# A change to a kernel

A Trainium2 kernel in Tile for eight cores. Each change is traced through the code before it is run; then its result is given, and at the end why.

## The inputs

From the reference program:

~~~python
D_MODEL = 1024
BATCH = 1
SEQ = 512
DEPTH = 1
DEC_BATCH = 1
DEC_SEQ = 1024
PAST_LEN = 128
MIX_DIM = D_MODEL
POOL_WINDOWS = (2, 4, 8, 16)
N_POOL_GROUPS = len(POOL_WINDOWS)
POOL_DIM = MIX_DIM // 2
POOL_GROUP_DIM = POOL_DIM // N_POOL_GROUPS
N_HEADS = 8
QK_NOPE_DIM = 64
QK_ROPE_DIM = 32
V_HEAD_DIM = 64
ATTN_DIM = N_HEADS * V_HEAD_DIM
Q_LORA_RANK = 384
KV_LORA_RANK = 256
ROPE_THETA = 10000.0
Q_BLOCK = 128
IN_PROJ_DIM = POOL_DIM + Q_LORA_RANK + KV_LORA_RANK + QK_ROPE_DIM
N_EXPERTS = 16
CAPACITY_FACTOR = 2
FFN_HIDDEN = 512
LN_EPS = 1e-5
RMS_EPS = 1e-6
DEEPNORM_ALPHA = (2.0 * DEPTH) ** 0.25
DEEPNORM_BETA = (8.0 * DEPTH) ** -0.25
kernel_name = "hybrid_pool_mla_expert_choice_encoder"
_drawn_inputs = setup_float32
def setup_float32(seed: int = 0) -> dict:
    key = jax.random.key(0)
    ks = jax.random.split(key, 24)
    f32 = jnp.float32
    L = DEPTH
    def nrm(k, shape, scale):
        return jax.random.normal(k, shape, f32) * scale
    return {
        "x_prompt": jax.random.normal(ks[0], (BATCH, SEQ, D_MODEL), f32),
        "x_sample": jax.random.normal(ks[1], (DEC_BATCH, DEC_SEQ, D_MODEL), f32),
        "ln_in_g": 1.0 + nrm(ks[2], (D_MODEL,), 0.02),
        "ln_in_b": nrm(ks[3], (D_MODEL,), 0.02),
        "w_in": nrm(ks[4], (L, D_MODEL, IN_PROJ_DIM), D_MODEL ** -0.5),
        "w_pool": nrm(ks[5], (L, N_POOL_GROUPS, POOL_GROUP_DIM, POOL_GROUP_DIM), POOL_GROUP_DIM ** -0.5),
        "pool_scale": 1.0 + nrm(ks[6], (L, POOL_DIM), 0.1),
        "q_norm_g": 1.0 + nrm(ks[7], (L, Q_LORA_RANK), 0.02),
        "w_uq": nrm(ks[8], (L, Q_LORA_RANK, N_HEADS * (QK_NOPE_DIM + QK_ROPE_DIM)), Q_LORA_RANK ** -0.5),
        "kv_norm_g": 1.0 + nrm(ks[9], (L, KV_LORA_RANK), 0.02),
        "w_ukv": nrm(ks[10], (L, KV_LORA_RANK, N_HEADS * (QK_NOPE_DIM + V_HEAD_DIM)), KV_LORA_RANK ** -0.5),
        "w_o": nrm(ks[11], (L, MIX_DIM, D_MODEL), MIX_DIM ** -0.5 * DEEPNORM_BETA),
        "ln1_g": 1.0 + nrm(ks[12], (L, D_MODEL), 0.02),
        "ln1_b": nrm(ks[13], (L, D_MODEL), 0.02),
        "w_router": nrm(ks[14], (L, D_MODEL, N_EXPERTS), D_MODEL ** -0.5),
        "w_gate": nrm(ks[15], (L, N_EXPERTS, D_MODEL, FFN_HIDDEN), D_MODEL ** -0.5),
        "w_up": nrm(ks[16], (L, N_EXPERTS, D_MODEL, FFN_HIDDEN), D_MODEL ** -0.5),
        "w_down": nrm(ks[17], (L, N_EXPERTS, FFN_HIDDEN, D_MODEL), FFN_HIDDEN ** -0.5 * DEEPNORM_BETA),
        "ln2_g": 1.0 + nrm(ks[18], (L, D_MODEL), 0.02),
        "ln2_b": nrm(ks[19], (L, D_MODEL), 0.02),
    }
def setup_float32(seed=0):
    import zlib
    import numpy as np
    out = dict(_drawn_inputs(seed))
    spreads = {}
    factors = {'ln_in_b': 2.879,
     'q_norm_g': 8.0,
     'kv_norm_g': 8.0,
     'ln2_g': 24.351,
     'ln2_b': 23.88,
     'pool_scale': 4.472,
     'ln1_g': 2.677,
     'ln1_b': 3.73}
    for name, (base, spread) in spreads.items():
        noise = np.random.default_rng([zlib.crc32(name.encode()), seed]).standard_normal(out[name].shape)
        drawn = base * np.exp(spread * noise) if base else spread * noise
        out[name] = __import__('jax').numpy.asarray(drawn.astype(out[name].dtype))
    for name, factor in factors.items():
        out[name] = (out[name] * factor).astype(out[name].dtype)
    return out
def setup_inputs():
    return {k: jnp.asarray(v).astype(jnp.bfloat16) for k, v in setup_float32(0).items()}
~~~

## The kernel

This version passes the check below. Parts that the changes do not touch are left out, as marked.

~~~python
import contextlib
import numpy as np
import concourse.bass as bass
from concourse import mybir
from concourse.libnrt import PhysicalAddress, get_dma_mask_from_physical, logical_to_physical_core_id
F32 = mybir.dt.float32
F16 = mybir.dt.float16
BF = mybir.dt.bfloat16
ALU = mybir.AluOpType
AF = mybir.ActivationFunctionType
AX = mybir.AxisListType
ALPHA = 2.0 ** 0.25
GROUPS = [list(range(8))]
CORE = ("core_a", "core_b", "hbm")
def input_shard_spec():
    return {
        "w_gate": (None, CORE, None, None),
        "w_up": (None, CORE, None, None),
        "w_down": (None, CORE, None, None),
    }
def _tables():
    inv = 1.0 / (10000.0 ** (np.arange(0, 32, 2, dtype=np.float64) / 32))
    rope = np.zeros((8, 128, 2, 192), np.float32)
    aux = np.ones((8, 4 * 192 + 222), np.float32)
    for p in range(8):
# ... lines 26 to 28 left out
        rope[p, :, 0] = np.tile(np.cos(ang), (8, 1))
        rope[p, :, 1] = np.tile(np.sin(ang), (8, 1))
# ... lines 31 to 43 left out
def on_act(nt, e, i):
    return e == 1
def route(arm, logical):
    r = logical % 8
    src, root = (PhysicalAddress.from_phys(logical_to_physical_core_id(c, arm.node_id_4), node_id=arm.node_id_4)
                 for c in (logical, logical - r))
    return r, root, get_dma_mask_from_physical(src.phys, root.phys)
def kernel(tc, ins, outs):
# ... lines 52 to 72 left out
    x1d = {"s": nc.dram_tensor("x1d_s", (8, 128, 1024), F16, kind="Internal"),
           "p": nc.dram_tensor("x1d_p", (8, 64, 1024), F16, kind="Internal")}
# ... lines 75 to 78 left out
    with contextlib.ExitStack() as ctx:
        W = ctx.enter_context(tc.sbuf_pool(name="W", bufs=1))
        A = ctx.enter_context(tc.sbuf_pool(name="A", bufs=1))
        T = ctx.enter_context(tc.sbuf_pool(name="T", bufs=2))
        cEA, cE1, cE2, cL, cG, cTP = (contextlib.ExitStack() for _ in range(6))
        EA = cEA.enter_context(tc.sbuf_pool(name="EA", bufs=1))
# ... lines 85 to 87 left out
        psum = {}
        def banks(nm, nbig, nsmall, nx=0):
            cps.close()
            kw = {"reuse_waits": "tile"} if psum else {}
            if nx < 0:
                psum["b"] = cps.enter_context(tc.psum_pool(name="PB" + nm, bufs=nbig, **kw))
                nbig = 0
            if nx > 1:
                psum["y"] = cps.enter_context(tc.psum_pool(name="PY" + nm, bufs=nx, **kw))
            if nx > 0:
                psum["x"] = cps.enter_context(tc.psum_pool(name="PX" + nm, bufs=1, **kw))
            psum["s"] = cps.enter_context(tc.psum_pool(name="PS" + nm, bufs=nsmall, **kw))
            if nbig:
                psum["b"] = cps.enter_context(tc.psum_pool(name="PB" + nm, bufs=nbig, **kw))
        def big(nm="big"):
            return psum["b"].tile([128, 1024], F32, tag="big", name=nm)
        def small(nm="small", dt=F32, n=512):
            return psum["s"].tile([128, n], dt, tag="small", name=nm)
        banks("0", 0, 8)
        xs, xp = ins["x_sample"], ins["x_prompt"]
        xA = E1.tile([128, 1024], BF, name="xA")
        xB = E1.tile([94, 1024], BF, name="xB")
        w_in = E1.tile([128, 8, 1184], BF, name="w_in_t")
        wv = ins["w_in"][0].rearrange("(k p) f -> p k f", p=128)
        def percol(nm, k, eng):
            h = ins[nm]
            src = h[:] if len(h.shape) == 1 else h[0, :]
            t = W.tile([128, k], BF, name=nm + "_c")
            eng.dma_start(out=t[:], in_=src.rearrange("(r p) -> p r", p=128))
            return t
        def f32(t, k, nm):
            f = W.tile([128, k], F32, name=nm)
            nc.gpsimd.tensor_copy(out=f[:], in_=t[:])
            return f
        ident = W.tile([128, 128], F16, name="ident")
# ... lines 123 to 132 left out
        w_ukv = E1.tile([128, 2, 1024], BF, name="w_ukv_t")
        nc.sync.dma_start(out=w_ukv[:], in_=ins["w_ukv"][0].rearrange("(k p) f -> p k f", p=128))
        rope = E1.tile([128, 2, 192], F32, name="rope")
        nc.sync.dma_start(out=rope[:], in_=rope_d[bass.ds(pid, 1)].rearrange("o p c t -> (o p) c t"))
        nc.sync.dma_start(out=w_in[:, :, 512:896], in_=wv[:, :, 512:896])
        w_uq = E1.tile([128, 3, 768], BF, name="w_uq_t")
        nc.sync.dma_start(out=w_uq[:], in_=ins["w_uq"][0].rearrange("(k p) f -> p k f", p=128))
        nc.sync.dma_start(out=w_in[:, :, 0:512], in_=wv[:, :, 0:512])
        aux = EA.tile([128, 990], F32, name="aux")
        nc.sync.dma_start(out=aux[:], in_=aux_d[bass.ds(pid, 1), :].to_broadcast([128, 990]))
        kidx = W.tile([128, 2], mybir.dt.int32, name="kidx")
        nc.sync.dma_start(out=kidx[:], in_=key_d[bass.ds(pid, 1)].rearrange("o p c -> (o p) c"))
        w_pool = EA.tile([128, 4, 128], BF, name="w_pool_t")
        nc.sync.dma_start(out=w_pool[:], in_=ins["w_pool"][0].rearrange("g c d -> c g d"))
        misct = W.tile([128, 176], F32, name="misct")
        nc.sync.dma_start(out=misct[:], in_=misc_d[:, :])
        sel = W.tile([6, 2, 128], F32, name="sel")
# ... lines 150 to 152 left out
        w_r = W.tile([128, 8, 16], BF, name="w_r_t")
        nc.sync.dma_start(out=w_r[:], in_=ins["w_router"][0].rearrange("(k p) f -> p k f", p=128))
        def bcast(nm, after):
            t = W.tile([128, 1024], BF, name=nm + "_t")
            nc.gpsimd.tensor_copy(out=t[0:1, 0:1], in_=after)
            h = ins[nm]
            src = h[:] if len(h.shape) == 1 else h[0, :]
            nc.sync.dma_start(out=t[:], in_=src.unsqueeze(0).to_broadcast([128, 1024]))
            return t
        tokc = W.tile([128, 8], F16, name="tokc")
        nc.sync.dma_start(out=tokc[:], in_=tok_d[:, :])
        w_o = W.tile([128, 8, 1024], BF, name="w_o_t")
        w_g = W.tile([128, 2, 8, 512], BF, name="w_g_t")
        w_u = W.tile([128, 2, 8, 512], BF, name="w_u_t")
        w_d = W.tile([128, 2, 4, 1024], BF, name="w_d_t")
        iota = misct[:, 0:128]
        onesq = W.tile([128, 128], BF, name="onesq")
        nc.vector.memset(onesq[:], 1.0)
        halves = W.tile([128, 2], BF, name="halves")
        nc.vector.memset(halves[:, 0:1], -1.0)
        nc.vector.memset(halves[:, 1:2], -0.5)
        zer = W.tile([128, 16], F16, name="zer")
        nc.vector.memset(zer[:], 0.0)
        mhalf = W.tile([128, 1], F32, name="mhalf")
        nc.vector.memset(mhalf[:], -0.5)
        warm = W.tile([128, 1], F32, name="warm")
        eps6 = W.tile([128, 1], F32, name="eps6")
        nc.vector.memset(eps6[:], 1e-6)
        eps96 = W.tile([128, 1], F32, name="eps96")
        nc.vector.memset(eps96[:], 96e-6)
        nc.scalar.activation(out=warm[:], in_=eps6[:], func=AF.Sqrt)
        def chunk(src, n, i):
            return src[i][:n] if isinstance(src, list) else src[:n, i * 512:(i + 1) * 512]
        def stats(src, n, eps=1e-5, pin=False):
            st = T.tile([128, 2, 6], F32, tag="st", name="st")
            for i in range(2):
                m = nc.vector.bn_stats(out=st[:n, i], in_=chunk(src, n, i))
                if pin:
                    tc.keep_in_program_order(m)
            mv = T.tile([128, 2], F32, tag="mv", name="mv")
            nc.vector.bn_aggr(out=mv[:n], in_=st[:n].rearrange("p a b -> p (a b)"))
            rs = T.tile([128, 2], F32, tag="rs", name="rs")
# ... lines 195 to 199 left out
        def normalize(dst, src, rs, n):
            nc.scalar.activation(out=dst[:n, 0:512], in_=chunk(src, n, 0), func=AF.Identity,
                                 scale=rs[:n, 0:1], bias=rs[:n, 1:2])
            nc.vector.tensor_scalar(out=dst[:n, 512:1024], in0=chunk(src, n, 1), scalar1=rs[:n, 0:1],
                                    scalar2=rs[:n, 1:2], op0=ALU.mult, op1=ALU.add)
        def affine(i, dst, src, g, b):
            if i % 2:
                nc.vector.tensor_scalar(out=dst, in0=src, scalar1=g, scalar2=b, op0=ALU.mult, op1=ALU.add)
            else:
                nc.scalar.activation(out=dst, in_=src, func=AF.Identity, scale=g, bias=b)
        xnA = E1.tile([128, 1024], F16, name="xnA")
        xnB = E1.tile([128, 1024], F16, name="xnB")
# ... lines 212 to 216 left out
        xT = A.tile([128, 8, 222], F16, name="xT")
        for (src, n, o) in ((xnA, 128, 0), (xnB, 94, 128)):
            ps = [small("pa", F16, 1024) for _ in range(2)]
            for k in range(8):
                nc.tensor.transpose(ps[k % 2][:, k // 2 * 128:k // 2 * 128 + n], src[:n, k * 128:(k + 1) * 128],
# ... lines 222 to 226 left out
        N = 207
        def latent(col, n, gf, nm, post, eps):
            lat = E1.tile([128, n, N], F16, name=nm)
            ps = [small("lat") for _ in range(n)]
            sq = T.tile([128, 3, N], BF, tag="sq", name="sq")
            for m in range(n):
# ... lines 233 to 236 left out
                nc.scalar.activation(out=sq[:, m], in_=p, func=AF.Square)
            pm = small("pm")
            for m in range(n):
                nc.tensor.matmul(pm[:, 0:N], lhsT=onesq[:], rhs=sq[:, m], start=m == 0, stop=m == n - 1)
            rs = T.tile([128, N], F32, tag="rsl", name="rsl")
# ... lines 242 to 247 left out
        q_src = EA.tile([128, 6, 192], F16, name="q_src")
        k_src = EA.tile([128, 6, 192], F16, name="k_src")
        v_src = EA.tile([128, 4, 192], F16, name="v_src")
        def evac(dst, p, i):
            for d, s in ((dst[:, 0:128], p[:, 0:128]), (dst[:, 128:192], p[:, 143:207])):
                if i % 2:
                    nc.vector.tensor_copy(out=d, in_=s)
                else:
                    nc.scalar.copy(out=d, in_=s)
        def rope_pair(dst, p1, p2):
            ca, sa = rope[:, 0], rope[:, 1]
            for (o, a, b_, op) in ((dst[:, 4], p1, p2, ALU.subtract), (dst[:, 5], p2, p1, ALU.add)):
                t1 = T.tile([128, 192], F32, tag="r1", name="r1")
                t2 = T.tile([128, 192], F32, tag="r2", name="r2")
                for (t, p, tb) in ((t1, a, ca), (t2, b_, sa)):
                    nc.vector.tensor_tensor(out=t[:, 0:128], in0=p[:, 0:128], in1=tb[:, 0:128], op=ALU.mult)
                    nc.vector.tensor_tensor(out=t[:, 128:192], in0=p[:, 143:207], in1=tb[:, 128:192], op=ALU.mult)
                nc.gpsimd.tensor_tensor(out=o, in0=t1[:], in1=t2[:], op=op)
        wr2 = E1.tile([128, 8, 2, 128], BF, name="wr2")
        wk2 = E1.tile([128, 2, 8, 128], BF, name="wk2")
        wq2 = E1.tile([128, 3, 6, 128], BF, name="wq2")
# ... lines 269 to 280 left out
        for m in range(2):
            p = small("kr")
            for k in range(8):
                nc.tensor.matmul(p[:, 0:N], lhsT=wr2[:, k, m], rhs=xT[:, k, 0:207], start=k == 0, stop=k == 7)
# ... lines 285 to 288 left out
        for m in range(8):
            p = small("kv")
            for r in range(2):
                nc.tensor.matmul(p[:, 0:N], lhsT=wk2[:, r, m], rhs=latk[:, r], start=r == 0, stop=r == 1)
            evac(k_src[:, m] if m < 4 else v_src[:, m - 4], p, m)
        qT = EA.tile([97, 8, 192], F16, name="qT")
        kT = EA.tile([97, 8, 192], F16, name="kT")
        vT = EA.tile([64, 8, 192], F16, name="vT")
        nc.gpsimd.memset(kT[96:97], 1.0)
        def xchg(pairs, stream, **kw):
            with tc.collective(replica_groups=GROUPS, shared_outs=[d for d, _ in pairs], sems=len(pairs),
                               stream=stream) as cc:
                incs = [cc.remote_dma_broadcast_einops(d, s, remote_sem=sem, **kw)
                        for (d, s), sem in zip(pairs, cc.sems)]
                sent = next(i for i in reversed(nc.cur_bb.bb.instructions) if "RemoteDMABroadcast" in type(i).__name__)
                for (d, s), sem, inc in zip(pairs, cc.sems, incs):
                    cc.wait_inc(sem, inc, acquire=[d])
            return sent
# ... lines 307 to 309 left out
        for m in (4, 5, 0, 1, 2, 3):
            p = small("q")
            for r in range(3):
                nc.tensor.matmul(p[:, 0:N], lhsT=wq2[:, r, m], rhs=latq[:, r], start=r == 0, stop=r == 2)
# ... lines 314 to 321 left out
        for g in range(4):
            p = small("u")
            for k in range(8):
                nc.tensor.matmul(p[:, 0:222], lhsT=w_in[:, k, g * 128:(g + 1) * 128], rhs=xT[:, k, :],
                                 start=k == 0, stop=k == 7)
            u = EA.tile([128, 222], F32, name="u%d" % g)
# ... lines 328 to 332 left out
        def load_expert(t, nm, e, after):
            nc.gpsimd.tensor_copy(out=t[0:1, e, 0, 0:1], in_=after)
            nc.sync.dma_start(out=t[:, e], in_=ins[nm][0, e].rearrange("(k p) f -> p k f", p=128))
# ... lines 336 to 339 left out
        iotaw = W.tile([128, 1024], F16, name="iotaw")
# ... lines 341 to 344 left out
        class Seq:
            pass
        banks("1", 3, 2)
        seqs = {}
        def prepare(nm, n):
            z = seqs[nm] = Seq()
            z.n, z.L, z.nq = n, 8 * n, 8 * n // 128
            if nm == "s":
                z.q, z.k, z.v = (t[:, :, 0:128] for t in (qT, kT, vT))
            else:
                cp = [E2.tile([r, 512], F16, name=x) for (x, r) in (("qp", 97), ("kp", 97), ("vp", 64))]
# ... lines 356 to 359 left out
            z.vA = E2.tile([128, z.nq, 65], F16, name="vA" + nm)
            nc.vector.memset(z.vA[:, :, 64:65], 1.0)
            z.mz = E2.tile([128, z.nq, 97], F16, name="mz" + nm)
            nc.gpsimd.memset(z.mz[:], 0.0)
            z.pT = E2.tile([128, z.nq, z.L], F16, name="pT" + nm)
            p = small("vt", F16, 1024)
            for i in range(z.nq):
                nc.tensor.transpose(p[:, i * 64:(i + 1) * 64], z.v[:, i], ident[0:64, 0:64])
            nc.vector.tensor_copy(out=z.vA[:, :, 0:64], in_=p[:, 0:64 * z.nq].rearrange("p (i d) -> p i d", d=64))
        prepare("s", 128)
        def row_max(z, i):
            p = big("s")
            for c in range(z.L // 512):
                nc.tensor.matmul(p[:, c * 512:(c + 1) * 512], lhsT=z.q[0:96, i],
                                 rhs=z.k[0:96, c * 4:(c + 1) * 4, :], start=True, stop=True)
            nc.vector.tensor_reduce(out=z.mz[:, i, 96:97], in_=p[:, 0:z.L], axis=AX.X, op=ALU.max, negate=True)
            pr = small("mr")
            nc.tensor.matmul(pr[0:97, 0:128], lhsT=z.mz[:, i], rhs=ident[:], start=True, stop=True)
            nc.scalar.copy(out=z.q[96:97, i], in_=pr[96:97, 0:128])
        def probs(z, h, i):
            p = big("st")
            for c in range(2):
                nc.tensor.matmul(p[:, c * 512:(c + 1) * 512], lhsT=z.k[0:97, 2 * i + c],
                                 rhs=z.q[0:97, h * 4:(h + 1) * 4, :], start=True, stop=True)
            nc.scalar.activation(out=z.pT[:, 2 * i:2 * i + 2, h * 512:(h + 1) * 512],
                                 in_=p[:].rearrange("p (c t) -> p c t", c=2), func=AF.Exp)
        def values(nm, lo, hi):
            z = seqs[nm]
            n = z.n
            for s in range(lo, hi):
                for i in range(z.nq):
                    nc.tensor.matmul(z.po[0:n, s * 128:s * 128 + 65], lhsT=z.pT[:, i, s * n:(s + 1) * n],
                                     rhs=z.vA[:, i], start=i == 0, stop=i == z.nq - 1)
            po3 = z.po[0:n].rearrange("p (s d) -> p s d", s=8)
            nc.vector.reciprocal(out=z.rec[:, lo:hi], in_=po3[:, lo:hi, 64])
            nc.vector.tensor_tensor(out=z.o_src[:, lo:hi], in0=po3[:, lo:hi, 0:64],
                                    in1=z.rec[:, lo:hi].unsqueeze(2).to_broadcast([n, hi - lo, 64]), op=ALU.mult)
        pscf = W.tile([128, 4], F32, name="pscf")
        nc.gpsimd.tensor_scalar(out=pscf[:], in0=psc_[:], scalar1=1 / ALPHA, scalar2=1.0, op0=ALU.mult, op1=ALU.mult)
        def pool_project(g):
            p2 = small("pl")
            nc.tensor.matmul(p2[:, 0:192], lhsT=w_pool[:, g], rhs=dbs[g][:], start=True, stop=True)
            nc.scalar.activation(out=mixT[:, g], in_=p2[:, 0:192], func=AF.Copy, scale=pscf[:, g:g + 1])
        S = seqs["s"]
# ... lines 404 to 409 left out
        P = seqs["p"]
        for nm, z in seqs.items():
            z.o_src = E2.tile([z.n, 8, 64], F16, name="o_src" + nm)
            z.rec = E2.tile([z.n, 8], F32, name="rec" + nm)
            z.o_all = A.tile([z.n, 8, 64], F16, name="o_all" + nm)
        mixT = A.tile([128, 4, 192], F16, name="mixT")
        dbs = []
        for g in range(4):
            cur = us[g]
            lo, hi = 1, 222
            for s in range(g + 1):
                nx = EA.tile([128, 222], F32, tag="s%d" % s, name="s%d" % s)
# ... lines 422 to 429 left out
            d = EA.tile([128, 192], F32, tag="d", name="d")
            db = EA.tile([128, 192], F16, name="db%d" % g)
            for (o, a, n) in ((0, 8, 128), (128, 151, 64)):
                nc.gpsimd.tensor_tensor(out=d[:, o:o + n], in0=cur[:, a:a + n],
                                        in1=aux[:, g * 192 + o:g * 192 + o + n], op=ALU.mult)
                nc.gpsimd.tensor_tensor(out=db[:, o:o + n], in0=d[:, o:o + n], in1=us[g][:, a:a + n],
                                        op=ALU.subtract)
            dbs.append(db)
        for i in range(4):
            probs(S, 1, i)
            row_max(P, i)
        g1c, b1c = f32(g1c_, 8, "g1c"), f32(b1c_, 8, "b1c")
        wrg = W.tile([128, 8, 16], F16, name="wrg")
        wrb = W.tile([128, 8, 16], F16, name="wrb")
        for k in range(8):
            nc.gpsimd.tensor_scalar(out=wrg[:, k], in0=w_r[:, k], scalar1=g1c[:, k:k + 1], scalar2=1.0,
                                    op0=ALU.mult, op1=ALU.mult)
            nc.gpsimd.tensor_scalar(out=wrb[:, k], in0=w_r[:, k], scalar1=b1c[:, k:k + 1], scalar2=1.0,
                                    op0=ALU.mult, op1=ALU.mult)
        ones16 = W.tile([128, 128], F16, name="ones16")
        nc.vector.memset(ones16[:], 1.0)
        identb = W.tile([128, 128], BF, name="identb")
        nc.vector.tensor_copy(out=identb[:], in_=ident[:])
        sel16 = W.tile([6, 2, 128], BF, name="sel16")
        nc.vector.tensor_copy(out=sel16[:], in_=sel[:])
        for g in range(4):
            pool_project(g)
        S.po = big("po")
        values("s", 0, 4)
        for i in range(2):
            probs(P, 0, i)
        values("s", 4, 8)
        OA = "R t S d -> S t R d"
        xchg([(S.o_all[:], S.o_src[:])], "os", rearrange=OA)
        P.po = big("po")
        values("p", 0, 8)
        xchg([(P.o_all[:], P.o_src[:])], "op", rearrange=OA)
        for e in range(2):
            load_expert(w_d, "w_down", e, P.o_all[0:1, 0, 0:1])
        cE2.close()
        cEA.close()
        L = cL.enter_context(tc.sbuf_pool(name="L", bufs=1, reuse_waits="tile"))
        banks("2", 0, 8)
        def attn_out(nm):
            z = seqs[nm]
            for c in range(2):
                for j in range(4):
                    m = nc.tensor.matmul(z.pm[c][0:z.n], lhsT=z.aT[:, j], rhs=w_o[:, 4 + j, c * 512:(c + 1) * 512],
                                         start=False, stop=j == 3)
                    if nm == "p":
                        tc.keep_in_program_order(m)
        for (nm, off) in (("s", 0), ("p", 128)):
            z = seqs[nm]
            n = z.n
            z.aT = A.tile([128, 4, n], F16, name="aT" + nm)
            z.pm = pm = [small("mix"), small("mix")]
            for j in range(4):
                for c in range(2):
                    m = nc.tensor.matmul(pm[c][0:n], lhsT=mixT[:, j, off:off + n], rhs=w_o[:, j, c * 512:(c + 1) * 512],
                                         start=j == 0, stop=False)
                    if nm == "p" and j == 0:
                        tc.keep_in_program_order(m)
            xo = 0 if nm == "s" else 143
            for k in range(8):
                nc.tensor.matmul(pm[k // 4][0:n, k % 4 * 128:(k % 4 + 1) * 128], lhsT=xT[:, k, xo:xo + n], rhs=ident[:],
                                 start=False, stop=False)
            p = small("at", F16, 1024)
            of = z.o_all[:].rearrange("t r d -> t (r d)")
            for j in range(4):
                nc.tensor.transpose(p[:, j * 128:j * 128 + n], of[:, j * 128:(j + 1) * 128], ident[0:n, 0:n])
            nc.vector.tensor_scalar(out=z.aT[:], in0=p[:, 0:512].rearrange("p (j t) -> p j t", j=4)[:, :, 0:n],
                                    scalar1=1 / ALPHA, scalar2=None, op0=ALU.mult)
            if nm == "s":
                attn_out("s")
        def one(nm, dt=F32, n=512):
            return psum["x"].tile([128, n], dt, tag="x", name=nm) if "x" in psum else small(nm, dt, n)
        def norm1(nm):
            z = seqs[nm]
            n = z.n
            pm = z.pm
            z.x1 = A.tile([n, 1024], F16, name="x1" + nm)
            normalize(z.x1, pm, stats(pm, n, 1e-5 / ALPHA ** 2, nm == "p"), n)
        def logits(nm):
            z = seqs[nm]
            n = z.n
            x1T = A.tile([128, 8, n], F16, name="x1T" + nm)
            ps = [one("x1t", F16, 1024) for _ in range(2)] if nm == "s" else [one("x1t", F16, 1024)] * 2
            w = 128 if nm == "s" else 64
            for k in range(8):
                o = (k % 4 if nm == "s" else k) * w
                nc.tensor.transpose(ps[k // 4][:, o:o + n], z.x1[:, k * 128:(k + 1) * 128],
                                    ident[0:n, 0:n])
            if nm == "s":
                p3 = [p[:, 0:512].rearrange("p (k t) -> p k t", k=4) for p in ps]
                nc.scalar.copy(out=x1T[:, 0:4], in_=p3[0])
                nc.vector.tensor_copy(out=x1T[:, 4:8], in_=p3[1])
            else:
                nc.scalar.copy(out=x1T[:], in_=ps[0][:, 0:512].rearrange("p (k t) -> p k t", k=8))
            z.pl = pl = one("lg")
            for k in range(8):
                nc.tensor.matmul(pl[0:n, 0:16], lhsT=ones16[:, 0:n], rhs=wrb[:, k], start=k == 0, stop=False)
            for k in range(8):
                nc.tensor.matmul(pl[0:n, 0:16], lhsT=x1T[:, k], rhs=wrg[:, k], start=False, stop=k == 7)
        def keys(nm):
            z = seqs[nm]
            n = z.n
            pl = z.pl
            nmx = T.tile([128, 1], F32, tag="nmx", name="nmx")
            m = nc.vector.tensor_reduce(out=nmx[:n], in_=pl[0:n, 0:16], axis=AX.X, op=ALU.max, negate=True)
            if nm == "p":
                tc.keep_in_program_order(m)
            ex = T.tile([128, 16], F32, tag="ex", name="ex")
            sm = T.tile([128, 1], F32, tag="sm", name="sm")
            nc.scalar.activation(out=ex[:n], in_=pl[0:n, 0:16], func=AF.Exp, bias=nmx[:n], accum_out=sm[:n])
            eng = nc.vector
            od = T.tile([128, 16], F32, tag="od", name="od")
            eng.tensor_scalar(out=od[:n], in0=ex[:n], scalar1=sm[:n], scalar2=-1.0, op0=ALU.subtract, op1=ALU.mult)
            eng.tensor_scalar(out=od[:n], in0=od[:n], scalar1=1e-30, scalar2=None, op0=ALU.max)
            nc.vector.reciprocal(out=od[:n], in_=od[:n])
            eng.tensor_tensor(out=od[:n], in0=od[:n], in1=ex[:n], op=ALU.mult)
            eng.tensor_scalar(out=od[:n], in0=od[:n], scalar1=1e-25, scalar2=None, op0=ALU.max)
            ki = od[:n].bitcast(mybir.dt.int32)
            nc.vector.tensor_scalar(out=ki, in0=ki, scalar1=-1024, scalar2=None, op0=ALU.bitwise_and)
            nc.vector.tensor_tensor(out=ki, in0=ki, in1=kidx[:n, (0 if nm == "s" else 1):(1 if nm == "s" else 2)]
                                    .to_broadcast([n, 16]), op=ALU.bitwise_or)
            parts = T.tile([128, 3, 16], BF, tag="parts", name="parts")
            rem = od
            for c in range(3):
                eng.tensor_copy(out=parts[:n, c], in_=rem[:n])
                if c < 2:
                    nr = T.tile([128, 16], F32, tag="rem%d" % c, name="rem%d" % c)
                    eng.tensor_tensor(out=nr[:n], in0=rem[:n], in1=parts[:n, c], op=ALU.subtract)
                    rem = nr
            asrc = A.tile([16, 3, n], BF, name="asrc" + nm)
            p = one("ap", BF, 1024)
            for c in range(3):
                nc.tensor.transpose(p[0:16, c * 128:c * 128 + n], parts[:n, c], identb[0:n, 0:n])
            copy = nc.vector.tensor_copy if nm == "s" else nc.scalar.copy
            copy(out=asrc[:], in_=p[0:16, 0:384].rearrange("p (c t) -> p c t", c=3)[:, :, 0:n])
            z.rows = A.tile([6, 8, n], BF, name="rows" + nm)
            if nm == "s":
                xchg([(z.rows[:], asrc[:])], "as", rearrange="R (S e) c t -> S (e c) R t")
            else:
                with tc.issue_after(x1_sent):
                    xchg([(z.rows[:], asrc[:])], "ap", rearrange="R (S e) c t -> S (e c) R t")
        def share_x1(nm):
            return xchg([(x1d[nm][:, :, :], seqs[nm].x1[:])], "as", repeat="R p f -> S R p f")
        norm1("s")
        logits("s")
        attn_out("p")
        keys("s")
        share_x1("s")
        norm1("p")
        x1_sent = share_x1("p")
        banks("3", 2, 3, 1)
        G = cG.enter_context(tc.sbuf_pool(name="G", bufs=1, reuse_waits="tile"))
        GC = cG.enter_context(tc.sbuf_pool(name="GC", bufs=4, reuse_waits="tile"))
        xe = L.tile([128, 8, 384], F16, name="xe")
        def gate_of(dst, hi, lo):
            nc.vector.tensor_scalar(out=dst, in0=hi, scalar1=lo, scalar2=1 / ALPHA, op0=ALU.add, op1=ALU.mult)
        def columns(nm):
            z = seqs[nm]
            n = z.n
            rf = z.rows[:].rearrange("p r t -> p (r t)")
            LEN, nt = z.L, z.nq
            cols = G.tile([128, nt, 2], F32, name="cols" + nm)
            ncols = G.tile([128, nt, 2], F32, name="ncols" + nm)
            gate = G.tile([128, nt, 2], F32, name="gate" + nm)
            z.cols, z.ncols, z.gate, z.rf = cols, ncols, gate, rf
            pc = small("pc")
            for j in range(nt):
                nc.tensor.matmul(pc[:, j * 2:j * 2 + 2], lhsT=rf[:, j * 128:(j + 1) * 128], rhs=sel16[:, :, 0],
                                 start=True, stop=True)
            pc3 = pc[:, 0:2 * nt].rearrange("p (j e) -> p j e", e=2)
            nc.vector.tensor_copy(out=cols[:], in_=pc3)
            nc.vector.tensor_scalar(out=ncols[:], in0=pc3, scalar1=-1.0, scalar2=None, op0=ALU.mult)
            nc.vector.tensor_scalar(out=gate[:], in0=cols[:], scalar1=1.0, scalar2=None, op0=ALU.add)
        def compare(nm):
            z = seqs[nm]
            n, LEN, nt = z.n, z.L, z.nq
            cols, ncols, gate, rf = z.cols, z.ncols, z.gate, z.rf
            pk = z.pk = small("rk")
            nc.tensor.matmul(pk[:, 0:2 * nt], lhsT=ident[:], rhs=zer[:, 0:2 * nt], start=True, stop=False,
                             skip_group_check=True)
            cnt = z.cnt = G.tile([128, nt, 2], F32, name="cnt" + nm)
            pbcs = []
            for e in range(2):
                pbc = big("bc") if nm == "s" else one("bc") if e else psum["y"].tile([128, 512], F32, tag="y", name="bc")
                for c in range(LEN // 512):
                    m = nc.tensor.matmul(pbc[:, c * 512:(c + 1) * 512], lhsT=sel16[:, e, :],
                                         rhs=rf[:, c * 512:(c + 1) * 512], start=True, stop=True)
                    if nm == "p":
                        tc.keep_in_program_order(m)
                pbcs.append(pbc)
            for i in range(nt):
                for e in range(2):
                    a = i * 128
                    C = GC.tile([128, 1024], BF, tag="C", name="C")
                    if on_act(nt, e, i):
                        nc.scalar.activation(out=C[:, a:LEN], in_=pbcs[e][:, a:LEN], func=AF.Sign,
                                             bias=ncols[:, i, e:e + 1], accum_out=cnt[:, i, e:e + 1])
                    else:
                        nc.vector.tensor_scalar(out=C[:, a:LEN], in0=pbcs[e][:, a:LEN], scalar1=cols[:, i, e:e + 1],
                                                scalar2=0.0, op0=ALU.is_gt, op1=ALU.add,
                                                accum_out=cnt[:, i, e:e + 1])
                    w = halves[:, 1:2] if on_act(nt, e, i) else halves[:, 0:1]
                    for j in range(i + 1, nt):
                        nc.tensor.matmul(pk[:, j * 2 + e:j * 2 + e + 1], lhsT=C[:, j * 128:(j + 1) * 128], rhs=w,
                                         start=False, stop=False, skip_group_check=True)
        def select(nm, mo):
            z = seqs[nm]
            n, LEN, nt = z.n, z.L, z.nq
            cols, gate, pk, cnt = z.cols, z.gate, z.pk, z.cnt
            rank = G.tile([128, nt, 2], F32, name="rank" + nm)
            sc = misct[:, mo:mo + 2 * nt].rearrange("p (j e) -> p j e", e=2)
            ct = misct[:, mo + 2 * nt:mo + 4 * nt].rearrange("p (j e) -> p j e", e=2)
            nc.vector.tensor_tensor(out=rank[:], in0=cnt[:], in1=sc, op=ALU.mult)
            nc.vector.tensor_tensor(out=rank[:], in0=rank[:], in1=ct, op=ALU.add)
            nc.vector.tensor_tensor(out=rank[:], in0=rank[:], in1=pk[:, 0:2 * nt].rearrange("p (j e) -> p j e", e=2),
                                    op=ALU.add)
            nc.vector.reciprocal(out=gate[:], in_=gate[:])
            nc.vector.tensor_tensor(out=gate[:], in0=gate[:], in1=cols[:], op=ALU.mult)
            val = G.tile([128, nt, 5], F16, name="val" + nm)
            nc.vector.tensor_copy(out=val[:, :, 0], in_=tokc[:, 0:nt])
            hi = val[:, :, 1:5].rearrange("p j (e c) -> p j e c", c=2)
            nc.vector.tensor_copy(out=hi[:, :, :, 0], in_=gate[:])
            nc.vector.tensor_tensor(out=hi[:, :, :, 1], in0=gate[:], in1=hi[:, :, :, 0], op=ALU.subtract)
            cap = n
            S_ = G.tile([128, nt, 2, cap], F16, name="S" + nm)
            for j in range(nt):
                for e in range(2):
                    nc.vector.tensor_scalar(out=S_[:, j, e], in0=iotaw[:, 0:cap], scalar1=rank[:, j, e:e + 1],
                                            scalar2=None, op0=ALU.is_equal)
            pv = small("pv")
            if nm == "s":
                for e in range(2):
                    for j in range(nt):
                        nc.tensor.matmul(pv[:, e * 8:e * 8 + 5], lhsT=S_[:, j, e], rhs=val[:, j],
                                         start=j == 0, stop=j == nt - 1)
            else:
                for j in range(nt):
                    m = nc.tensor.matmul(pv[:, 0:5], lhsT=S_[:, j].rearrange("p e s -> p (e s)"), rhs=val[:, j],
                                         start=j == 0, stop=j == nt - 1)
                    tc.keep_in_program_order(m)
            ne = 2 if nm == "s" else 1
            pvs = G.tile([128, ne, 8], F32, name="pvs" + nm)
            nc.vector.tensor_copy(out=pvs[:, :, 0:5], in_=pv[:, 0:ne * 8].rearrange("p (e c) -> p e c", c=8)[:, :, 0:5])
            idx = G.tile([128, ne], mybir.dt.uint32, name="idx" + nm)
            nc.vector.tensor_copy(out=idx[:], in_=pvs[:, :, 0])
            z.rows_x = []
            for e in range(ne):
                r = (G if nm == "s" else L).tile([128, 1024], F16, name="gx%s%d" % (nm, e))
                with tc.issue_after(x1_sent):
                    nc.gpsimd.indirect_dma_start(r[:], None, x1d[nm][:, :, :].rearrange("r p f -> (r p) f"),
                                                 bass.IndirectOffsetOnAxis(ap=idx[:, e:e + 1], axis=0))
                z.rows_x.append(r)
            z.gt = L.tile([128, ne], F32, name="gt" + nm)
            if nm == "s":
                for e in range(2):
                    gate_of(z.gt[:, e:e + 1], pvs[:, e, 1 + 2 * e:2 + 2 * e], pvs[:, e, 2 + 2 * e:3 + 2 * e])
            else:
                for e in range(2):
                    r = slice(e * 64, e * 64 + 64)
                    gate_of(z.gt[r], pvs[r, 0, 1 + 2 * e:2 + 2 * e], pvs[r, 0, 2 + 2 * e:3 + 2 * e])
            z.st = L.tile([128, ne, LEN], F16, name="st" + nm)
            z.pvs = pvs
        columns("s")
        compare("s")
        select("s", 128)
        pw = small("pw")
        for i in range(8):
            tc.keep_in_program_order(nc.tensor.matmul(pw[:], lhsT=identb[:], rhs=w_g[:, 0, 0, :], start=True, stop=True))
        logits("p")
        keys("p")
        banks("3b", 0, 2, 5)
        columns("p")
        compare("p")
        for h in range(4):
            p = psum["y"].tile([128, 1024], F16, tag="y", name="xe")
            for k in range(2):
                for e in range(2):
                    o = (k * 2 + e) * 128
                    nc.tensor.transpose(p[:, o:o + 128], seqs["s"].rows_x[e][:, (h * 2 + k) * 128:(h * 2 + k + 1) * 128],
                                        ident[:])
            for k in range(2):
                kk = h * 2 + k
                affine(h, xe[:, kk].rearrange("p (a b) -> p a b", a=3)[:, 0::2],
                       p[:, k * 256:k * 256 + 256].rearrange("p (e s) -> p e s", e=2),
                       g1c[:, kk:kk + 1], b1c[:, kk:kk + 1])
        del psum["x"]
        nc.scalar.activation(out=warm[:], in_=seqs["p"].cnt[:, 3, 1:2], func=AF.Silu, scale=0.0)
        banks("4", 2, 4, -1)
        def expert_in_p():
            z = seqs["p"]
            for h in range(4):
                p = small("xe", F16, 1024)
                for k in range(2):
                    kk = h * 2 + k
                    tc.keep_in_program_order(
                        nc.tensor.transpose(p[:, k * 128:(k + 1) * 128], z.rows_x[0][:, kk * 128:(kk + 1) * 128],
                                            ident[:]))
                for k in range(2):
                    kk = h * 2 + k
                    affine(h, xe[:, kk, 128:256], p[:, k * 128:(k + 1) * 128], g1c[:, kk:kk + 1],
                           b1c[:, kk:kk + 1])
        ys = L.tile([128, 2, 1024], BF, name="ys")
        yp = L.tile([128, 1024], BF, name="yp")
        def expert(nm, e):
            n = seqs[nm].n
            a = (256 if nm == "s" else 192) * e + (0 if nm == "s" or e else 128)
            hT = L.tile([128, 4, n], BF, name="hT%s%d" % (nm, e))
            for f in range(4):
                pg, pu = small("pg"), small("pu")
                for (p, w) in ((pg, w_g), (pu, w_u)):
                    for k in range(8):
                        m = nc.tensor.matmul(p[:, 0:n], lhsT=w[:, e, k, f * 128:(f + 1) * 128], rhs=xe[:, k, a:a + n],
                                             start=k == 0, stop=k == 7)
                        if nm == "p" and k == 0:
                            tc.keep_in_program_order(m)
                sg = T.tile([128, 128], F32, tag="sg", name="sg")
                nc.scalar.activation(out=sg[:, 0:n], in_=pg[:, 0:n], func=AF.Silu)
                nc.vector.tensor_tensor(out=hT[:, f], in0=sg[:, 0:n], in1=pu[:, 0:n], op=ALU.mult)
            return hT
        hTs = [expert("s", 0)]
        select("p", 160)
        for nm in ("s", "p"):
            z = seqs[nm]
            for e in range(2 if nm == "s" else 1):
                nc.vector.tensor_scalar(out=z.st[:, e], in0=iotaw[:, 0:z.L], scalar1=z.pvs[:, e, 0:1], scalar2=None,
                                        op0=ALU.is_equal)
        for nm in ("s", "p"):
            z = seqs[nm]
            n = z.n
            if nm == "s":
                ax1 = L.tile([n, 1024], F16, name="ax1s")
                z.ax1 = [ax1[:, 0:512], ax1[:, 512:1024]]
            else:
                ax1 = L.tile([128, 512], F16, name="ax1p")
                z.ax1 = [ax1[0:64], ax1[64:128]]
            for c in range(2):
                cs = slice(c * 512, (c + 1) * 512)
                nc.gpsimd.tensor_copy(out=z.ax1[c][0:1, 0:1], in_=seqs["p"].gt[0:1, 0:1])
                nc.gpsimd.tensor_tensor(out=z.ax1[c], in0=z.x1[:, cs], in1=g1[:n, cs], op=ALU.mult)
                nc.gpsimd.tensor_tensor(out=z.ax1[c], in0=z.ax1[c], in1=b1[n * c:n * c + n, cs] if nm == "p" else b1[:, cs], op=ALU.add)
        hTs.append(expert("s", 1))
        expert_in_p()
        cG.close()
        TP = cTP.enter_context(tc.sbuf_pool(name="TP", bufs=1, reuse_waits="tile"))
        for e in range(2):
            pd = [small("pd"), small("pd")]
            for c in range(2):
                for f in range(4):
                    nc.tensor.matmul(pd[c][:], lhsT=hTs[e][:, f], rhs=w_d[:, e, f, c * 512:(c + 1) * 512],
                                     start=f == 0, stop=f == 3)
            gt = seqs["s"].gt[:, e:e + 1]
            nc.scalar.activation(out=ys[:, e, 0:512], in_=pd[0][:], func=AF.Copy, scale=gt)
            nc.vector.tensor_scalar(out=ys[:, e, 512:1024], in0=pd[1][:], scalar1=gt, scalar2=None,
                                    op0=ALU.mult)
        banks("5", 0, 8)
        z = seqs["s"]
        z.part = L.tile([128, 2, 8, 512], BF, tag="bigs", name="parts_")
        z.recv = TP.tile([128, 2, 8, 512], BF, name="recvs")
        for c in range(2):
            for j in range(8):
                p = small("cb")
                for e in range(2):
                    nc.tensor.matmul(p[:], lhsT=z.st[:, e, j * 128:(j + 1) * 128],
                                     rhs=ys[:, e, c * 512:(c + 1) * 512], start=e == 0, stop=e == 1)
                (nc.vector.tensor_copy if j % 2 else nc.scalar.copy)(out=z.part[:, c, j], in_=p[:])
            xchg([(z.recv[:, c], z.part[:, c])], "rs%d" % c, rearrange="R p S d -> S p R d")
        hTp = [expert("p", e) for e in range(2)]
        z = seqs["p"]
        pd = [[small("pd") for e in range(2)] for c in range(2)]
        for c in range(2):
            for f in range(4):
                for e in range(2):
                    nc.tensor.matmul(pd[c][e][e * 64:e * 64 + 64], lhsT=hTp[e][:, f],
                                     rhs=w_d[:, e, f, c * 512:(c + 1) * 512], start=f == 0, stop=f == 3)
        for e in range(2):
            r = slice(e * 64, e * 64 + 64)
            nc.vector.tensor_scalar(out=yp[r, 0:512], in0=pd[0][e][r], scalar1=z.gt[r], scalar2=None, op0=ALU.mult)
            nc.scalar.activation(out=yp[r, 512:1024], in_=pd[1][e][r], func=AF.Copy, scale=z.gt[r])
        z.part = TP.tile([128, 8, 512], BF, name="partp")
        z.recv = TP.tile([128, 8, 512], BF, name="recvp")
        for r in range(8):
            p = small("cb")
            for c in range(2):
                nc.tensor.matmul(p[c * 64:c * 64 + 64], lhsT=z.st[:, 0, r * 64:(r + 1) * 64],
                                 rhs=yp[:, c * 512:(c + 1) * 512], start=True, stop=True)
            (nc.vector.tensor_copy if r % 2 else nc.scalar.copy)(out=z.part[:, r], in_=p[:])
        xchg([(z.recv[:], z.part[:])], "rp", rearrange="R p S d -> S p R d")
        for nm in ("s", "p"):
            z = seqs[nm]
            n = z.n
            pf = [small("pf"), small("pf")]
            for c in range(2):
                cr = slice(c * 64, c * 64 + 64) if nm == "p" else slice(0, 128)
                nc.tensor.matmul(pf[c][0:n], lhsT=ident[cr, cr], rhs=z.ax1[c], start=True, stop=False)
            if nm == "s":
                for c in range(2):
                    for r in range(8):
                        nc.tensor.matmul(pf[c][:], lhsT=identb[:], rhs=z.recv[:, c, r], start=False, stop=r == 7)
            else:
                for r in range(8):
                    for c in range(2):
                        cr = slice(c * 64, c * 64 + 64)
                        nc.tensor.matmul(pf[c][0:64], lhsT=identb[cr, cr], rhs=z.recv[cr, r], start=False, stop=r == 7)
            st = T.tile([128, 2, 6], F32, tag="st", name="st")
            for c in range(2):
                nc.vector.bn_stats(out=st[:n, c], in_=pf[c][:n])
            mv = T.tile([128, 2], F32, tag="mv", name="mv")
            nc.vector.bn_aggr(out=mv[:n], in_=st[:n].rearrange("p a b -> p (a b)"))
            rs = T.tile([128, 2], F32, tag="rs", name="rs")
            nc.vector.tensor_scalar(out=rs[:n, 0:1], in0=mv[:n, 1:2], scalar1=1e-5 / ALPHA ** 2, scalar2=None, op0=ALU.add)
            nc.gpsimd.tensor_tensor(out=rs[:n, 0:1], in0=rs[:n, 0:1], in1=mhalf[:n], op=ALU.pow)
            xm = TP.tile([128, 2, 512], F32, tag="xm", name="xm" + nm)[:n]
            yn = TP.tile([n, 1024], F16, name="yn" + nm)
# ... lines 847 to 854 left out
            yall = L.tile([n, 8, 1024], BF, tag="big" + nm, name="yall" + nm)
# ... lines 856 to 874 left out
~~~

## The check

Each version is built for the chip and then run in the instruction-level simulator with its race detector on. The run must end, and the outputs must be finite and agree with the reference within bounds. A version can fail by a data race, a semaphore race, a deadlock, NaN or inf, wrong values, a read of memory that it has not written, or a refusal by the build. The simulator fills memory that was never written with NaN and refuses most reads of bytes that still belong to an earlier tile. Tile gives a tile its slot at its first write; tiles of one tag take their slots in the order in which the code first writes them, while other ready work may be reordered; a deadlock over slots is found when the kernel is built.

## Change 1, to the kernel above

~~~diff
--- before.py
+++ after.py
@@ -530,7 +530,7 @@
                 nc.tensor.matmul(pl[0:n, 0:16], lhsT=ones16[:, 0:n], rhs=wrb[:, k], start=k == 0, stop=False)
             for k in range(8):
                 nc.tensor.matmul(pl[0:n, 0:16], lhsT=x1T[:, k], rhs=wrg[:, k], start=False, stop=k == 7)
-        def keys(nm):
+        def softmax(nm):
             z = seqs[nm]
             n = z.n
             pl = z.pl
@@ -541,6 +541,11 @@
             ex = T.tile([128, 16], F32, tag="ex", name="ex")
             sm = T.tile([128, 1], F32, tag="sm", name="sm")
             nc.scalar.activation(out=ex[:n], in_=pl[0:n, 0:16], func=AF.Exp, bias=nmx[:n], accum_out=sm[:n])
+            z.ex, z.sm = ex, sm
+        def keys(nm):
+            z = seqs[nm]
+            n = z.n
+            ex, sm = z.ex, z.sm
             eng = nc.vector
             od = T.tile([128, 16], F32, tag="od", name="od")
             eng.tensor_scalar(out=od[:n], in0=ex[:n], scalar1=sm[:n], scalar2=-1.0, op0=ALU.subtract, op1=ALU.mult)
@@ -563,7 +568,9 @@
             asrc = A.tile([16, 3, n], BF, name="asrc" + nm)
             p = one("ap", BF, 1024)
             for c in range(3):
-                nc.tensor.transpose(p[0:16, c * 128:c * 128 + n], parts[:n, c], identb[0:n, 0:n])
+                m = nc.tensor.transpose(p[0:16, c * 128:c * 128 + n], parts[:n, c], identb[0:n, 0:n])
+                if nm == "p":
+                    tc.keep_in_program_order(m)
             copy = nc.vector.tensor_copy if nm == "s" else nc.scalar.copy
             copy(out=asrc[:], in_=p[0:16, 0:384].rearrange("p (c t) -> p c t", c=3)[:, :, 0:n])
             z.rows = A.tile([6, 8, n], BF, name="rows" + nm)
@@ -577,6 +584,7 @@
         norm1("s")
         logits("s")
         attn_out("p")
+        softmax("s")
         keys("s")
         share_x1("s")
         norm1("p")
@@ -598,8 +606,10 @@
             z.cols, z.ncols, z.gate, z.rf = cols, ncols, gate, rf
             pc = small("pc")
             for j in range(nt):
-                nc.tensor.matmul(pc[:, j * 2:j * 2 + 2], lhsT=rf[:, j * 128:(j + 1) * 128], rhs=sel16[:, :, 0],
-                                 start=True, stop=True)
+                m = nc.tensor.matmul(pc[:, j * 2:j * 2 + 2], lhsT=rf[:, j * 128:(j + 1) * 128], rhs=sel16[:, :, 0],
+                                     start=True, stop=True)
+                if nm == "p":
+                    tc.keep_in_program_order(m)
             pc3 = pc[:, 0:2 * nt].rearrange("p (j e) -> p j e", e=2)
             nc.vector.tensor_copy(out=cols[:], in_=pc3)
             nc.vector.tensor_scalar(out=ncols[:], in0=pc3, scalar1=-1.0, scalar2=None, op0=ALU.mult)
@@ -660,7 +670,7 @@
                 for e in range(2):
                     nc.vector.tensor_scalar(out=S_[:, j, e], in0=iotaw[:, 0:cap], scalar1=rank[:, j, e:e + 1],
                                             scalar2=None, op0=ALU.is_equal)
-            pv = small("pv")
+            pv = (small if nm == "s" else big)("pv")
             if nm == "s":
                 for e in range(2):
                     for j in range(nt):
@@ -700,10 +710,8 @@
         for i in range(8):
             tc.keep_in_program_order(nc.tensor.matmul(pw[:], lhsT=identb[:], rhs=w_g[:, 0, 0, :], start=True, stop=True))
         logits("p")
-        keys("p")
+        softmax("p")
         banks("3b", 0, 2, 5)
-        columns("p")
-        compare("p")
         for h in range(4):
             p = psum["y"].tile([128, 1024], F16, tag="y", name="xe")
             for k in range(2):
@@ -716,9 +724,12 @@
                 affine(h, xe[:, kk].rearrange("p (a b) -> p a b", a=3)[:, 0::2],
                        p[:, k * 256:k * 256 + 256].rearrange("p (e s) -> p e s", e=2),
                        g1c[:, kk:kk + 1], b1c[:, kk:kk + 1])
+        keys("p")
+        columns("p")
+        compare("p")
         del psum["x"]
         nc.scalar.activation(out=warm[:], in_=seqs["p"].cnt[:, 3, 1:2], func=AF.Silu, scale=0.0)
-        banks("4", 2, 4, -1)
+        banks("4", 2, 4)
         def expert_in_p():
             z = seqs["p"]
             for h in range(4):
~~~

### Trace

1. Diff in order.
   - `softmax` is cut from the head of `keys`; `z.ex, z.sm` carry the T tiles `ex` and `sm`.
   - The three `parts` transposes into `ap` (PSUM tag "x") are pinned for "p".
   - `softmax("s")` is called directly before `keys("s")`.
   - The `pc` matmuls of `columns` (tag "small") are pinned for "p".
   - `pv` of `select("p")` moves from tag "small" to tag "big".
   - After `logits("p")` only `softmax("p")` runs before `banks("3b", 0, 2, 5)`; `keys`, `columns` and `compare` for "p" follow the `xe` transposes.
   - `banks("4", 2, 4, -1)` loses its -1, so small precedes big.

2. Names. Does the rest of `keys` still use something that moved? It uses `z`, `n`, `ex`, `sm`, `eng`, all bound again. The rest of `keys` uses neither `pl` nor `nmx`. Both calls of `keys` have a `softmax` of the same sequence before them, so `z.ex` and `z.sm` exist. `Seq` is a plain class and takes the attributes.

3. T slots. Can `ex` of "p" be overwritten before the late `keys("p")`? Tag "ex" has `bufs=2` and two tiles in all: "s" takes the first slot, "p" the second. The same holds for "sm" and "nmx". No third tile of these tags is printed between `softmax("p")` and `keys("p")`: the code there has only transposes and `affine`. The values stand until the `od` operations read them.

4. Banks in phase 3. `banks("3", 2, 3, 1)` opens x (1 bank), small (3) and big (2 × 2 banks): eight. If pools are laid in opening order, x is bank 0, small 1-3, big 4-7. `logits("p")` writes `x1t`, then `lg`, in the one x slot. `softmax("p")` reads `lg` twice, by the maximum and by Exp.

5. Banks in phase 3b: y 5, x 1, small 2, eight again: y 0-4, x 5, small 6-7. Does the first `xe` tile land on `lg` while it is still read? Under that layout y slot 0 is bank 0. The pool is opened with `reuse_waits="tile"`, so its first write waits for the release of `lg`, after Exp. Exp needs `nmx` from VectorE and nothing from the `xe` transposes, so the wait is met.

6. y slots by hand. h=0 takes slot 0, h=1 slot 1, h=3 slot 3; then `compare("p")` asks for y once, for e=0, and gets slot 4. Five tiles, five slots: no tile has to wait for another of its pool. Each is 2 KiB: [128, 1024] F16 or [128, 512] F32. The highest transpose offset is 3 × 128 = 384, ending at 512.

7. x slot in 3b. `keys("p")` now takes `ap` from PX3b, since `psum["x"]` was replaced by `banks("3b")`; earlier it came from PX3. BF16 [128, 1024] is 2048 bytes, one bank. The next x tile is `bc` for e=1. Could `bc` wait for ever on `ap`? `ap` is freed by `nc.scalar.copy` into `asrc`, which comes before the exchange, and `bc` needs the exchanged `rows`. The dependence runs one way.

8. Is a transpose output of `ap` legal? n=64, offsets 0, 128, 256, each a run of 64 two-byte elements: even length, 4-byte start. The Trainium skill says a two-byte transpose places each element properly under exactly those conditions, and clears the bank's bits without accumulating. The region read is `[:, :, 0:n]`, so the unwritten columns 64-127 of each group are not touched.

9. Pinning and deadlock. From the `pw` matmuls to `expert_in_p`, TensorE pins in code order: eight `pw`, three `ap` transposes, four `pc` matmuls, two `bc` matmuls, four `pv`, then those of `expert_in_p`. Does any need a later one? `ap` needs `parts`, from softmax. `pc` needs `rows` of "p", from `ap`. `bc` needs `rows`; `pv` needs `S_` from `rank`. If pins also hold the unpinned `xe` transposes in front, those need the gathers of "s", which need `idx` of "s" and the x1 exchange, neither of which needs `ap` of "p". No cycle forms under either reading.

10. GpSimd order. The gathers of "s" stand in `select("s")`, and the "ap" exchange stands after them both before and after the change. Both are behind `x1_sent`, which needs `norm1("p")`. Does a peer's `rows` block a peer's x1? x1 is sent before either. Every core runs the same sequence, and the exchange keeps its own stream and `acquire=[d]`. No semaphore count or buffer of an exchange changed.

11. Phase 4 layout. Without -1, nx=0: small is 4 banks (0-3) and big 2 × 2 (4-7); total eight. `expert("s", 0)` writes pg, pu, pg, pu over y 0-3, the `xe` tiles. These are freed by `affine`, which does not need the experts; the experts read `xe` anyway. `psum["x"]` was deleted and its pool closed, and no later `one(...)` call is printed. Stale `psum["y"]` has no later printed use either.

12. `pk` outlives pool 3b: `select("p")` reads it after `banks("4")`. Can a phase-4 tile destroy it? `pk` is in bank 6 or 7 (`pc`, `rk` order), under big slot 1. The only printed big tile in phase 4 is `pv`. If it took slot 0 it covers banks 4-5, over `bc` e=0 and `bc` e=1; if another slot, the per-tile wait holds until the `rank` add has read `pk`. That add precedes `S_`, which `pv` needs, so waiting cannot close a loop.

13. `pv` contents. `pv` is now [128, 1024] F32. For "p", `ne` is 1; the matmul writes `[:, 0:5]` with start at j=0 and stop at j=3, within one bank. The copy takes `[:, 0:8]` viewed as c=8, columns 0:5 only, all written. For "s", `pv` remains small in pool 3.

14. `banks("5", 0, 8)` overlays big slot 0 with smalls. Is `pv` still live? Its only reader is the `pvs` copy on VectorE, in `select("p")`; the later gates and `st` read `pvs` in SBUF. The reuse wait covers the copy.

15. Other moved reads. `warm` reads `cnt[:, 3, 1:2]` of "p": nt = 512/128 = 4, and `on_act` is true for e=1, so the Sign activation's `accum_out` at i=3 has written it; `compare("p")` still precedes it. `affine` writes only columns 0-127 and 256-383 of `xe`; `expert_in_p` fills 128-255. GC tag "C" keeps its order: "s" tiles, then "p". G tiles have names per sequence and the same sizes. No SBUF growth is added.

16. Weighing. Nothing fails certainly or possibly in the steps above. The riskiest new access is the `xe` transpose onto the bank of `lg`, closed by the per-tile reuse wait after Exp; next is `pk` surviving its pool, closed by the same mechanism and by `pv` depending on `rank`. The part not visible is the scheduler's treatment of the added pins, though their dependences run forward. The forecast is a pass.

Verdict before the run: it passes the check (chance of passing: 87 in 100).

### Result

The version passed the check.

## Why change 1 passed

A near version deadlocked:

~~~text
concourse.bass_interp.DeadlockException: Deadlock detected!
Core 0, ins I-1322, BassTilePoolBoundary (release boundary of pool PX3) from kernel.py::90 deadlocked waiting for instruction I-1364, InstActivation from kernel.py::543 to complete in instruction I-1322
Core 0, ins I-1322, BassTilePoolBoundary (release boundary of pool PX3) from kernel.py::90 deadlocked waiting for instruction I-1361, InstTensorReduce from kernel.py::538 to complete in instruction I-1322
Core 0, ins I-1322, BassTilePoolBoundary (release boundary of pool PX3) from kernel.py::90 deadlocked waiting for instruction I-3155, BassTileRelease from test.py::544 to start in instruction I-1322
[cut]
~~~

From that version to this one:

~~~diff
--- before.py
+++ after.py
@@ -531,5 +531,5 @@
             for k in range(8):
                 nc.tensor.matmul(pl[0:n, 0:16], lhsT=x1T[:, k], rhs=wrg[:, k], start=False, stop=k == 7)
-        def keys(nm):
+        def softmax(nm):
             z = seqs[nm]
             n = z.n
@@ -542,4 +542,9 @@
             sm = T.tile([128, 1], F32, tag="sm", name="sm")
             nc.scalar.activation(out=ex[:n], in_=pl[0:n, 0:16], func=AF.Exp, bias=nmx[:n], accum_out=sm[:n])
+            z.ex, z.sm = ex, sm
+        def keys(nm):
+            z = seqs[nm]
+            n = z.n
+            ex, sm = z.ex, z.sm
             eng = nc.vector
             od = T.tile([128, 16], F32, tag="od", name="od")
@@ -580,4 +585,5 @@
         logits("s")
         attn_out("p")
+        softmax("s")
         keys("s")
         share_x1("s")
@@ -705,4 +711,5 @@
             tc.keep_in_program_order(nc.tensor.matmul(pw[:], lhsT=identb[:], rhs=w_g[:, 0, 0, :], start=True, stop=True))
         logits("p")
+        softmax("p")
         banks("3b", 0, 2, 5)
         for h in range(4):
~~~

In the near version the Exp and the maximum stood inside `keys`, with no `softmax("p")` call before `banks("3b", 0, 2, 5)`. `lg` comes from `one("lg")` in pool PX3, and `banks` begins with `cps.close()`, which releases PX3. Its two readers, `nc.vector.tensor_reduce(out=nmx[:n], ...)` and the `AF.Exp` activation, were therefore written after the close.

The printed part of the message shows the release boundary of PX3 waiting for an InstTensorReduce and an InstActivation, besides a tile release. The rule comes from the message: the boundary waits for the pool's readers, so a reader written behind the close is waited for by a boundary ahead of it. The message is cut before the reverse wait. Likely the `xe` tiles of the new pools wait on the boundary, and the pinned reduce stays behind their work in order. A late reader alone does not deadlock: in the version that passed, the `rank` add of `select("p")` reads `pk` after `banks("4", 2, 4)` has closed the pool of `pk`.

Here `softmax("p")` precedes `banks("3b", 0, 2, 5)`, so both readers of `lg` are issued before PX3 is closed. What remains in `keys("p")` needs from the softmax only `ex` and `sm`, which live in T in SBUF (`z.ex, z.sm = ex, sm`), and takes `ap` from the new x pool. Tag "ex" has two slots and two tiles, so the late read finds its values.

On a chip. No chip run of this version is shown, and a pass in the simulator leaves that open.

The trace in hindsight. The forecast was right. Steps 4 and 5 decided it: they put the reads of `lg` in `softmax("p")`, ahead of 3b, and closed the risk because Exp needs "nothing from the `xe` transposes". They treat the overlay as a bank-reuse wait and do not mention that a reader written after the close can deadlock when it stands behind work of the new pools.



Step 5's bank layout is stated as conditional, and its per-tile waiting is inferred from the `reuse_waits` argument. Step 9 leaves the meaning of a pin open and argues both readings. The pass settles, for the simulator only, the doubts over `pk`, the pins and the stale pools.

To carry over. When a call is moved past a point that closes and reopens PSUM pools, look in each closing pool for a tile with a reader written after the close: that reader must not stand behind work that waits for the tile's bank. The safe form reads the tile before the close and keeps the values needed later in SBUF.
